# A change to a kernel

A Trainium2 kernel in raw Bass. Each change is traced through the code before it is run; then its result is given, and at the end why.

## The inputs

From the reference program:

~~~python
D_MODEL = 2048
BATCH = 1
SEQ = 256
DEPTH = 2
DEC_BATCH = 8
DEC_SEQ = 4
PAST_LEN = 2048
PAGE_SIZE = 128
N_MIXERS = 2
HEAD_SIZE = 64
N_HEADS = D_MODEL // HEAD_SIZE
DECAY_LORA = max(32, int(round(D_MODEL ** 0.5 * 1.8 / 32)) * 32)
AAA_LORA = max(32, int(round(D_MODEL ** 0.5 * 1.8 / 32)) * 32)
MV_LORA = max(32, int(round(D_MODEL ** 0.5 * 1.3 / 32)) * 32)
GATE_LORA = max(32, int(round(D_MODEL ** 0.8 * 0.6 / 32)) * 32)
GN_EPS = 64e-5
LN_EPS = 1e-5
POOL_WINDOWS = (2, 4, 8, 16)
POOL_GROUPS = len(POOL_WINDOWS)
POOL_GROUP_WIDTH = D_MODEL // POOL_GROUPS
POOL_BUF = max(POOL_WINDOWS) - 1
D_FF = int(math.ceil(8 * D_MODEL / 3 / 256)) * 256
ALPHA = (2 * DEPTH) ** 0.25
BETA = (8 * DEPTH) ** -0.25
N_RWKV = (DEPTH + N_MIXERS - 1) // N_MIXERS
N_POOL = DEPTH // N_MIXERS
kernel_name = "rwkv7_pool_interleaved_deepnorm_step"
_drawn_inputs = setup_inputs
def setup_inputs(seed: int = 0) -> dict:
    key = jax.random.key(seed)
    ks = iter(jax.random.split(key, 40))
    nrm = lambda shape, s: jax.random.normal(next(ks), shape, jnp.float32) * s
    D, H, N = D_MODEL, N_HEADS, HEAD_SIZE
    G, W = POOL_GROUPS, POOL_GROUP_WIDTH
    nv = max(N_RWKV - 1, 1)
    return {
        "x_prompt": nrm((BATCH, SEQ, D), 1.0),
        "x_sample": nrm((DEC_BATCH, DEC_SEQ, D), 1.0),
        "state_wkv": nrm((N_RWKV, DEC_BATCH, H, N, N), 0.3),
        "state_shift": nrm((N_RWKV, DEC_BATCH, D), 1.0),
        "state_pool": nrm((N_POOL, DEC_BATCH, POOL_BUF, D), 1.0),
        "ln_g": 1.0 + nrm((DEPTH, 2, D), 0.05),
        "ln_b": nrm((DEPTH, 2, D), 0.02),
        "rw_mu": jax.random.uniform(next(ks), (N_RWKV, 6, D), jnp.float32),
        "rw_wr": nrm((N_RWKV, D, D), D ** -0.5),
        "rw_wk": nrm((N_RWKV, D, D), D ** -0.5),
        "rw_wv": nrm((N_RWKV, D, D), D ** -0.5),
        "rw_wo": nrm((N_RWKV, D, D), D ** -0.5 * BETA),
        "rw_w0": jax.random.uniform(next(ks), (N_RWKV, D), jnp.float32, -3.0, 1.0),
        "rw_w1": nrm((N_RWKV, D, DECAY_LORA), D ** -0.5),
        "rw_w2": nrm((N_RWKV, DECAY_LORA, D), 0.1 * DECAY_LORA ** -0.5),
        "rw_a0": nrm((N_RWKV, D), 0.1),
        "rw_a1": nrm((N_RWKV, D, AAA_LORA), D ** -0.5),
        "rw_a2": nrm((N_RWKV, AAA_LORA, D), 0.3 * AAA_LORA ** -0.5),
        "rw_v0": nrm((nv, D), 0.1),
        "rw_v1": nrm((nv, D, MV_LORA), D ** -0.5),
        "rw_v2": nrm((nv, MV_LORA, D), 0.3 * MV_LORA ** -0.5),
        "rw_g1": nrm((N_RWKV, D, GATE_LORA), D ** -0.5),
        "rw_g2": nrm((N_RWKV, GATE_LORA, D), GATE_LORA ** -0.5),
        "rw_kk": 0.85 + nrm((N_RWKV, D), 0.05),
        "rw_ka": 1.0 + nrm((N_RWKV, D), 0.05),
        "rw_rk": nrm((N_RWKV, H, N), 0.1),
        "rw_gn_g": 1.0 + nrm((N_RWKV, D), 0.05),
        "rw_gn_b": nrm((N_RWKV, D), 0.02),
        "pool_w": nrm((N_POOL, G, W, W), W ** -0.5 * BETA),
        "pool_scale": 1.0 + nrm((N_POOL, D), 0.1),
        "ffn_w_in": nrm((DEPTH, D, 2 * D_FF), D ** -0.5),
        "ffn_w_down": nrm((DEPTH, D_FF, D), D_FF ** -0.5 * BETA),
    }
def setup_inputs(seed=0):
    import zlib
    import numpy as np
    out = dict(_drawn_inputs(seed))
    spreads = {}
    factors = {'rw_w1': 5.821, 'rw_w2': 5.273, 'rw_kk': 12.206, 'rw_gn_g': 5.953, 'rw_gn_b': 21.806}
    for name, (base, spread) in spreads.items():
        noise = np.random.default_rng([zlib.crc32(name.encode()), seed]).standard_normal(out[name].shape)
        drawn = base * np.exp(spread * noise) if base else spread * noise
        out[name] = jnp.asarray(drawn.astype(out[name].dtype))
    for name, factor in factors.items():
        out[name] = (out[name] * factor).astype(out[name].dtype)
    return out
~~~

## The kernel

This version passes the check below. Parts that the changes do not touch are left out, as marked.

~~~python
from contextlib import ExitStack
import numpy as np
import concourse.bass as bass
from concourse import mybir
F32 = mybir.dt.float32
F32R = mybir.dt.float32r
ACT = mybir.ActivationFunctionType
ALU = mybir.AluOpType
D = 2048
SEQ = 256
NSEQ, NSTEP = 8, 4
NS = NSEQ * NSTEP
T = SEQ + NS
# ... lines 14 to 16 left out
P = 128
KC = D // P
FC = FF // P
HG = FC // 2
HH2 = HG // 2
# ... lines 22 to 25 left out
LN_EPS = 1e-5
GN_EPS = 64e-5
DECAY = -float(np.exp(-0.5))
CH = 64
SLAB = dict(first=4, ffn0=24, pool=176, ffn1=180)
OUT = dict(first=0, o=20, ffn0=36, pool=156, ffn1=172)
FFN_SLABS, FFN_OUTS = 76, 60
# ... lines 33 to 45 left out
MU_ROW = dict(r=0, w=1, k=2, v=3, a=4, g=5)
# ... lines 47 to 84 left out
    def __init__(self, eng, sem, per=0):
        self.eng, self.sem, self.per, self.i, self.n = eng, sem, per, 0, 0
# ... lines 87 to 93 left out
def build(nc, x_prompt, x_sample, state_wkv, state_shift, state_pool, ln_g, ln_b, rw_mu, rw_wr, rw_wk, rw_wv,
# ... lines 95 to 98 left out
    with ctx:
        base = (nc.sbuf_base + 31) // 32 * 32
        place = {}
        def at(name, shape, dt, offset):
            n = 4
            for s in shape[1:]:
                n *= s
            place[name] = (offset, offset + n)
            return nc.alloc_sbuf_tensor_at(name, shape, dt, offset=base + offset)
        def after(name):
            return place[name][1]
        def sem(name):
            return ctx.enter_context(nc.semaphore(name))
        RAW = at("RAW", [P, 4, 2048], F32, 0)
        WH = at("WH", [P, 2, 2048], F32R, after("RAW"))
        WL = at("WL", [P, 2, 2048], F32R, after("WH"))
        X = at("X", [P, KC, T + 1], F32, after("WL"))
        XPS = at("XPS", [P, KC, NS], F32, after("X"))
        PAR = at("PAR", [P, 3 * P], F32, after("XPS"))
        OMU = at("OMU", [P, 96], F32, after("PAR"))
        CP = at("CP", [P, 4 * P], F32, after("OMU"))
        TM = at("TM", [P, 2, T], F32, after("CP"))
        LHH = at("LHH", [P, 4, T], F32R, after("TM"))
        LHL = at("LHL", [P, 4, T], F32R, after("LHH"))
        MH = [None, None]
        ML = [None, None]
        MH[0] = at("MH0", [P, KC, T], F32R, after("LHL"))
        ML[0] = at("ML0", [P, KC, T], F32R, after("MH0"))
        MH[1] = at("MH1", [P, KC, T], F32R, after("ML0"))
# ... lines 128 to 150 left out
        off = [0]
# ... lines 152 to 185 left out
        hid = place["MH1"][0]
        HH = at("HH", [P, HG, T], F32R, hid)
        HL = at("HL", [P, HG, T], F32R, after("HH"))
# ... lines 189 to 194 stand in the diff
        YN = at("YN", [P, KC, NS], F32, after("TR"))
        CI = at("CI", [P, 192], F32, max(after("YN"), after("HL")))
        DP = at("DP", [P, KC, T], F32, after("CI"))
        PAST = at("PAST", [P, D], F32, place["DP"][0])
        assert after("DP") <= after("XX")
        YROW = at("YROW", [P, 3, D], F32, place["LNS"][1])
        assert after("YROW") <= after("XX")
        PS = [ctx.enter_context(nc.psum_tensor(f"PS{i}", [P, 512], F32)) for i in range(8)]
        SUM = at("SUM", [P, T], F32, place["LHH"][0])
        IDN = CP[:, 0:P]
        AVG = CP[:, P:2 * P]
        HEADS = CP[:, 2 * P:3 * P]
        HEADAVG = CP[:, 3 * P:4 * P]
        cm = [0]
# ... lines 209 to 230 left out
        def par(name, c):
            return PAR[:, bass.ds(PCOL[name] + c, 1)]
# ... lines 233 to 248 left out
        out_free = sem("out_free")
# ... lines 250 to 276 left out
        final_stores = sem("final_stores")
# ... lines 278 to 356 left out
        def evicted(n):
            kind, at = OUTPUTS[n]
            return {"gate": (yg_ready, at + 1), "early": (early_ready, at + 1),
                    "late": (out_free, 4 + OUT["o"] + at + 1)}[kind]
        OUTPUTS = [("gate", c) for c in range(12)] + [("early", m) for m in range(KC)] + [("gate", c) for c in range(12, 16)]
# ... lines 362 to 370 stand in the diff
            sp.dma_start(CP[:, :], c_perm).then_inc(const_in, 16)
            for b in range(4):
                cols = slice(b * 512, (b + 1) * 512)
                sp.dma_start(XROW[:, b, 0:2, :], x_prompt[0][:, cols].rearrange("(a p) n -> p a n", p=P))\
# ... lines 375 to 377 left out
                sp.dma_start(XROW[NS:NS + NSEQ, b, 2, :], state_shift[0][:, cols]).then_inc(xrow_in[b], 16)
            def slab(s, slot, dst, src):
                sp.wait_ge(lo_ready, s + 1)
                sp.dma_start(dst, src).then_inc(raw_landed[slot], 16)
            for n, name in enumerate(FIRST):
# ... lines 383 to 390 left out
                if n == 3:
                    sp.wait_ge(x_ready, KC)
                    sp.dma_start(XKEEP, X[:, :, 1:T + 1]).then_inc(xkept, 16)
            sp.wait_ge(mt_ready, 5 * KC)
            def fetch(p):
                for j in range(PIECES):
                    slot = j % 3
                    sp.wait_ge(pc_lo, p * PIECES + (j + 1))
                    cs = bass.ds(p * P, P)
# ... lines 400 to 417 left out
            for e, (kind, m, a) in enumerate(UNITS):
# ... lines 419 to 426 left out
                if e == len(UNITS) - 1:
                    sp.wait_ge(wkv_done, 2)
# ... lines 429 to 432 left out
            def ffn(layer):
                w_down = ffn_w_down[layer]
                for g in range(2):
# ... lines 436 to 439 left out
                    with sp.Fori(0, KC // 2) as i:
                        for j in range(4):
                            r0 = (g * HG + (j % 2) * HH2) * P
                            slab(s + 2 * HG + 4 * i + j, j,
                                 RAW[:, j, 0:HH2 * P].rearrange("p (k m) -> p k m", k=HH2),
                                 w_down[r0:r0 + HH2 * P, bass.ds((2 * i + j // 2) * P, P)]
                                 .rearrange("(k p) m -> p k m", p=P))
            ffn(0)
            for j in range(4):
# ... lines 449 to 456 stand in the diff
            for j in range(4):
                pool.sem_inc(raw_landed[j], 16)
            pool.sem_inc(hi_ready, SLAB["first"])
            pool.sem_inc(lo_ready, SLAB["first"] + 4)
            pool.sem_inc(slab_used, SLAB["first"] + 2)
            pool.sem_inc(out_free, 4)
# ... lines 463 to 508 left out
            pool.wait_ge(slab_used, 2 + SLAB["ffn0"])
# ... lines 510 to 515 left out
                    results(z, i, True)
            for z in pairs:
                results(z, KC // 2 - 1, False)
# ... lines 519 to 549 stand in the diff
                pe.matmul(out, wh, xh, start=first, stop=False)
                pe.matmul(out, wh, xl, start=False, stop=False)
                return pe.matmul(out, wl, xh, start=False, stop=last)
            def take_slab(s):
                pe.wait_ge(lo_ready, s + 5)
            def take_bank(o):
                pe.wait_ge(out_free, o + 1)
# ... lines 557 to 609 left out
            def pair(z, p, i, part, done):
# ... lines 611 to 622 left out
                if part == DENSE:
                    def ready(steps, step, turn=0):
# ... lines 625 to 676 left out
                if part == FRONT:
# ... lines 678 to 707 left out
                    for t in range(2):
                        for h in range(2):
                            for r in range(2):
                                cs = slice(t * P + r * CH, t * P + (r + 1) * CH)
# ... lines 712 to 730 left out
                for lv in LEVELS[part]:
# ... lines 732 to 739 left out
                    if lv == 1:
                        for h in range(2):
                            pe.matmul(PA[lo32(h), 128:128 + HN], z.SM[hi32(h), 0:NS], z.TS[hi32(h), 2, :],
                                      start=True, stop=True)
                        for h in range(2):
                            ins = pe.matmul(PA[hr[h], 192:192 + NS], z.TS[lo32(h), 0, :], z.STT[lo32(h), :],
# ... lines 746 to 753 stand in the diff
                        await_step(z.dve, "uvx", i)
                        for h in range(2):
# ... lines 756 to 846 left out
            def units():
# ... lines 848 to 854 left out
                for e, (kind, m, a) in enumerate(UNITS):
                    pe.wait_ge(pc_lo, 3 + ALL + e + 1)
                    slot = e % SLOTS
                    if kind == "gate":
                        for c in range(2):
                            take_output(n)
                            for k in range(2):
                                cs = slice((2 * k + c) * P, (2 * k + c + 1) * P)
# ... lines 863 to 883 left out
            turns("pe", pair, out)
            for _ in out:
# ... lines 886 to 895 stand in the diff
                    for c in range(KC):
                        g = c // 4
# ... lines 898 to 908 stand in the diff
                    o0 = OUT[f"ffn{layer}"] + g * FFN_OUTS
                    def up(j, k):
                        return three(PS[j][:, 0:T], WH[:, j % 2, k * P:(k + 1) * P], WL[:, j % 2, k * P:(k + 1) * P],
                                     MH[0][:, k, :], ML[0][:, k, :], k == 0, k == KC - 1)
# ... lines 913 to 918 left out
                    if g == 0:
                        take_slab(s0 + 1)
                        take_bank(o0 + 1)
                        for k in range(KC):
                            pe.wait_ge(ln["lo"], HALVED[lnk] + k + 1)
# ... lines 924 to 932 left out
                    s1, o1 = s0 + 2 * HG, o0 + 2 * HG
                    hidden_before = 2 + (2 * layer + g) * HG
                    pe.wait_ge(hl_ready, hidden_before + HH2)
                    def outputs(i, js):
                        for j in js:
                            c = 4 * i + j // 2
                            take_slab(s1 + 8 * i + j)
                            if j % 2 == 0:
                                take_bank(o1 + c)
                            for k in range(HH2):
                                kk = (j % 2) * HH2 + k
                                if kk == HG - 1 and isinstance(i, int):
                                    pe.wait_ge(hl_ready, hidden_before + HG)
                                ins = three(PS[j // 2][:, 0:T], WH[:, j % 2, k * P:(k + 1) * P],
# ... lines 947 to 971 stand in the diff
                take_slab(SLAB["pool"] + j)
                for m in range(4):
                    o = OUT["pool"] + 4 * j + m
                    take_bank(o)
                    for k in range(4):
                        c = k * 512 + m * P
# ... lines 978 to 997 stand in the diff
        def _(act):
            def hi(q, j, s, n=2048, rows=P):
                act.wait_ge(raw_landed[j], 16 * (q + 1))
                act.wait_ge(slab_used, s + 1)
                act.activation(WH[0:rows, j % 2, 0:n], RAW[0:rows, j, 0:n], ACT.Copy).then_inc(hi_ready, 1)
            def mix_hi(name, c):
# ... lines 1004 to 1008 left out
                act.activation(MH[m][:, c, :], mixed, ACT.Copy).then_inc(mixhi_ready, 1)
            for c in range(KC):
                act.wait_ge(x_turned, c + 1)
                act.activation(X[:, c, 1:T + 1], PS[c % 6][:, 0:T], ACT.Copy).then_inc(x_ready, 1)
            act.wait_ge(omu_ready, 1)
            widths = [KC * DL if name in ("w", "a") else 2048 for name in FIRST]
            def first_hi(n):
                s = SLAB["first"] + n
                if n == 2:
                    act.wait_ge(raw_landed[s % 4], 16 * (s // 4 + 1))
                    act.activation(RH[:, :], RAW[:, s % 4, :], ACT.Copy).then_inc(hi_ready, 1)
                    return
                hi(s // 4, s % 4, s, widths[n])
            def low_rank(j, n, rows, f):
                act.wait_ge(slab_used, SLAB["first"] + 2 + n + 1)
# ... lines 1024 to 1078 left out
                        act.wait_ge(z.ndve.sem, z.ndve.value("cen", done))
                        z.nact.done(act.activation(z.YT, one(R, chunk(z, done)), ACT.Square), "sq")
                    if step == "var":
                        act.wait_ge(z.npe.sem, z.npe.value("var", done))
                        z.nact.done(act.activation(z.YT, PC[:, 0:T], ACT.Copy, bias=GN_EPS), "var")
                    if step == "sd":
                        act.wait_ge(z.nact.sem, z.nact.value("var", done))
# ... lines 1086 to 1188 left out
            def last_mix(c):
                if c % 4 == 0:
                    act.wait_ge(*place_given("v", c))
                act.activation(MIXV[:, c, :], X[:, c, 1:T + 1], ACT.Copy,
                               scale=OMU[:, MU_ROW["v"] * KC + c:MU_ROW["v"] * KC + c + 1]).then_inc(tm_ready, 1)
# ... lines 1194 to 1207 left out
            def units():
                unit_hi(2)
                n = 0
                for e in range(len(UNITS) + 1):
                    unit_hi(e + AHEAD)
                    if e:
                        kind, m, a = UNITS[e - 1]
                        if kind == "gate":
                            for c in range(2 * m, 2 * m + 2):
                                act.wait_ge(yg_ready, c + 1)
                                act.activation(MH[0][:, c, :], R[:, c, :], ACT.Copy).then_inc(ygh_ready, 1)
                        if kind == "early" and a == EARLY - 1:
                            act.wait_ge(pc_used, 3 + ALL + e)
                            act.activation(OP[:, m, :], (D0, D1)[m % 2][:, 0:T], ACT.Copy).then_inc(early_ready, 1)
# ... lines 1222 to 1224 left out
            for _ in out:
                pass
# ... lines 1227 to 1249 stand in the diff
                    s0 = SLAB[f"ffn{layer}"] + g * FFN_SLABS
                    o0 = OUT[f"ffn{layer}"] + g * FFN_OUTS
                    def up(i, last):
                        for j in range(4):
                            hi(s0 // 4 + i + (j + 2) // 4, (j + 2) % 4, s0 + 4 * i + j + 2,
                               HH2 * P if last and j >= 2 else 2048)
                            if j % 2:
# ... lines 1257 to 1261 left out
                                act.activation(TM[:, b, :], PS[j - 1][:, 0:T], ACT.Sigmoid).then_inc(sg_ready, 1)
                                act.wait_ge(hid_ready, n + 1)
                                act.activation(HH[:, bass.ds(hc, 1), :].rearrange("p a t -> p (a t)"), TM[:, b, :],
                                               ACT.Copy).then_inc(hh_ready, 1)
                    with act.Fori(0, HG // 2 - 1) as i:
# ... lines 1267 to 1283 stand in the diff
                act.activation(MH[0][:, gs, :], DP[:, gs, :], ACT.Copy).then_inc(pl["hi"], 1)
            def pool_alpha(g):
                xs = X[:, 4 * g:4 * g + 4, 1:T + 1]
                act.wait_ge(pl["trT"], g + 1)
                act.activation(xs, xs, ACT.Copy, scale=ALPHA).then_inc(pl["alpha"], 1)
# ... lines 1289 to 1292 left out
            for q in range(4):
                act.wait_ge(pl["trT"], q + 1)
                act.activation(TR[:, q * 512:(q + 1) * 512], PS[(7, 5)[q % 2]][0:48, :], ACT.Copy).then_inc(tr_ready, 1)
            pool_hi(1)
            pool_alpha(1)
            act.wait_ge(tr_ready, 4)
# ... lines 1299 to 1303 left out
            pool_hi(3)
            pool_slab(3)
# ... lines 1306 to 1315 stand in the diff
                dve.wait_ge(hi_ready, s + 1)
                dve.tensor_tensor(WL[0:rows, j % 2, 0:n], RAW[0:rows, j, 0:n], WH[0:rows, j % 2, 0:n].bitcast(F32),
                                  ALU.subtract).then_inc(lo_ready, 1)
            def mix(name, c):
                row = MU_ROW[name] * KC + c
                if MIX[name] * KC + c >= 2:
                    dve.wait_ge(mixlo_ready, MIX[name] * KC + c - 1)
                dve.scalar_tensor_tensor(out=TM[:, c % 2, :], in0=XX[:, c, :], scalar=PAR[:, row:row + 1],
                                         in1=X[:, c, 1:T + 1], op0=ALU.mult, op1=ALU.add).then_inc(mt_ready, 1)
# ... lines 1325 to 1330 left out
            dve.memset(X[:, :, 0:1], 0.0).then_inc(edge_ready, 1)
            dve.wait_ge(edge_ready, 1)
            for c in range(KC):
# ... lines 1334 to 1339 left out
                if c % 4 == 3:
                    cs = slice(c - 3, c + 1)
# ... lines 1342 to 1424 left out
                        dve.wait_ge(z.npe.sem, z.npe.value("mean", done))
                        dve.wait_ge(z.dve.sem, z.dve.value("yout", done))
                        z.ndve.done(dve.tensor_tensor(y, y, PB[:, 0:T], ALU.subtract), "cen")
                    if step == "rest":
                        dve.wait_ge(z.nact.sem, z.nact.value("sd", done))
# ... lines 1430 to 1432 left out
                        z.ndve.done(dve.tensor_tensor(y, y, z.BON, ALU.add), "done")
# ... lines 1434 to 1459 left out
                    link(dve.tensor_tensor_scan(z.CS[:, :], NOTSTART, z.SG, 0.0, ALU.mult, ALU.add), "cs")
# ... lines 1461 to 1590 left out
            def units():
# ... lines 1592 to 1596 left out
                for e in range(len(UNITS) + 2):
# ... lines 1598 to 1602 left out
                    if 0 < e <= len(UNITS):
# ... lines 1604 to 1607 left out
                                dve.wait_ge(z.ndve.sem, z.ndve.value("done", c // 2))
# ... lines 1609 to 1614 left out
                        if kind == "late":
                            dve.wait_ge(pc_used, 3 + ALL + e)
                            dve.tensor_tensor(X[:, m, 1:T + 1], X[:, m, 1:T + 1], (D0, D1)[m % 2][:, 0:T], ALU.add)\
                               .then_inc(out_free, 1)
                    unit_lo(e + AHEAD)
                    b = e - (len(UNITS) - KC)
                    if 0 <= b < 4:
                        cs = slice(4 * b, 4 * b + 4)
# ... lines 1623 to 1625 left out
                        dve.scalar_tensor_tensor(out=X[:, cs, 1:T + 1], in0=X[:, cs, 1:T + 1], scalar=ALPHA,
                                                 in1=OP[:, cs, :], op0=ALU.mult, op1=ALU.add).then_inc(added, 1)
# ... lines 1628 to 1632 left out
                dve.wait_ge(z.ndve.sem, z.ndve.value("done", KC // 2 - 1))
            dve.sem_inc(wkv_done, 1)
            for _ in out:
# ... lines 1636 to 1664 stand in the diff
                    scaled(c + 3)
# ... lines 1666 to 1671 stand in the diff
                    o0 = OUT[f"ffn{layer}"] + g * FFN_OUTS
                    def up(i, last):
                        for j in range(4):
                            lo(s0 + 4 * i + j + 2, (j + 2) % 4, HH2 * P if last and j >= 2 else 2048)
                            if j % 2:
# ... lines 1677 to 1686 left out
                                dve.sem_inc(out_free, 2)
# ... lines 1688 to 1693 left out
                    s1, o1 = s0 + 2 * HG, o0 + 2 * HG
                    def down(i, j):
                        c = 4 * i + j // 2
                        dve.wait_ge(slab_used, s1 + 8 * i + j + 3)
                        if g == 0:
                            ins = dve.scalar_tensor_tensor(out=xcur(c), in0=xcur(c), scalar=ALPHA,
                                                           in1=PS[j // 2][:, 0:T], op0=ALU.mult, op1=ALU.add)
                        else:
                            ins = dve.tensor_tensor(xcur(c), xcur(c), PS[j // 2][:, 0:T], ALU.add)
                        ins.then_inc(out_free, 1)
                    with dve.Fori(0, KC // 4 - 1) as i:
                        for j in range(8):
                            if j % 2:
                                down(i, j)
# ... lines 1708 to 1717 stand in the diff
            def before_pool():
# ... lines 1719 to 1732 stand in the diff
            link(dve.tensor_copy(YT4[:, :, :, 0], new.rearrange("p c (b t) -> p c b t", t=NSTEP)[:, :, :, 0]))
            for t in (2, 3):
                dve.tensor_tensor(YT4[:, 4:KC, :, t], YT4[:, 4:KC, :, t], YT4[:, 4:KC, :, t - 2], ALU.add)\
# ... lines 1736 to 1740 left out
            def low(g):
                gs = slice(4 * g, 4 * g + 4)
                dve.wait_ge(pl["hi"], g + 1)
# ... lines 1744 to 1759 left out
            def outputs(j):
                dve.wait_ge(pl["alpha"], j + 1)
                for m in range(4):
                    n = 4 * j + m
                    dve.wait_ge(row_ready, n + 1)
                    dve.scalar_tensor_tensor(out=X[:, n, 1:T + 1], in0=PS[m][:, 0:T], scalar=par("scale", n),
                                             in1=X[:, n, 1:T + 1], op0=ALU.mult, op1=ALU.add).then_inc(out_free, 1)
# ... lines 1767 to 1783 left out
            outputs(2)
            lo(SLAB["pool"] + 4, 0)
            outputs(3)
# ... lines 1787 to 1801 stand in the diff
_OUTS = [(1, SEQ, D), (NSEQ, NSTEP, D), (1, 1, H, HN, HN), (1, 1, D), (1, 1, BUF, D), (1, NSEQ, H, HN, HN),
         (1, NSEQ, D), (1, NSEQ, BUF, D)]
# ... lines 1804 to 1819 left out
~~~

## The check

Each version is built for the chip and then run in the instruction-level simulator with its race detector on. The run must end, and the outputs must be finite and agree with the reference within bounds. A version can fail by a data race, a semaphore race, a deadlock, NaN or inf, wrong values, a read of memory that it has not written, or a refusal by the build. The simulator fills memory that was never written with NaN and refuses most reads of bytes that still belong to an earlier tile.

## Change 1, to the kernel above

~~~diff
--- before.py
+++ after.py
@@ -189,6 +189,8 @@
         assert after("HL") <= after("XX")
         SQ = at("SQ", [P, KC, T], F32, hid)
         LNS = at("LNS", [P, 2, T], F32, after("SQ"))
+        SQS = at("SQS", [P, KC, T], F32, place["MH0"][0])
+        CMS = at("CMS", [P, 3, T], F32, place["ML0"][0])
         EP = [at("EP0", [P, KC, BUF + SEQ], F32, hid)]
         EP.append(at("EP1", [P, KC, BUF + SEQ], F32, after("LNS")))
         TR = at("TR", [48, D], F32, after("EP1"))
@@ -362,9 +364,19 @@
         OUTPUTS += [("late", m) for m in range(KC)]
         ln = {n: sem("ln_" + n) for n in ("x", "mean", "cen", "sq", "var", "sd", "rstd", "scaled", "done", "lo", "sum")}
         HALVED = {0: 0, 2: KC}
+        st = {n: sem("st_" + n) for n in ("x", "c", "cm", "fix", "shift", "sq", "tree", "all", "mean", "cen", "d2", "var",
+                                          "v", "sd", "rstd", "z", "done", "done2")}
+        LAST_OUT = {1: 4 + OUT["ffn0"] + 2 * FFN_OUTS - KC, 3: 4 + OUT["ffn1"] + 2 * FFN_OUTS - KC}
         pl = {n: sem("pool_" + n) for n in ("pastT", "ext", "d", "hi", "lo", "trT", "self", "alpha")}
         tr_stored = sem("tr_stored")
         yt = {n: sem("yt_" + n) for n in ("T", "free")}
+        past_in, inv_in, tr_ready = sem("past_in"), sem("inv_in"), sem("tr_ready")
+        yrow_dve, yrow_act = sem("yrow_dve"), sem("yrow_act")
+        YACT = [4, 5, 6, 8, 10]
+        YDVE = [z for z in range(12) if z not in YACT]
+        YBANK = [0, 1, 2, 3, 6, 7]
+        def turned_out(z):
+            return (yrow_act, YACT.index(z) + 1) if z in YACT else (yrow_dve, YDVE.index(z) + 1)
         block = ctx.enter_context(nc.Block())
         @block.sync
         def _(sp):
@@ -449,8 +461,16 @@
                 slab(SLAB["pool"] + j, j, RAW[:, j, :].rearrange("p (k m) -> p k m", k=4),
                      pool_w[0, j].rearrange("(k p) m -> p k m", p=P))
             ffn(1)
-        past_in, inv_in, tr_ready = sem("past_in"), sem("inv_in"), sem("tr_ready")
-        yrow_ready = sem("yrow_ready")
+            for q in range(4):
+                cs = slice(q * 512, (q + 1) * 512)
+                for z in (3 * q, 3 * q + 1):
+                    sp.wait_ge(*turned_out(z))
+                sp.dma_start(y_prompt[0].rearrange("(a p) d -> p a d", p=P)[:, :, cs], YROW[:, 0:2, cs])\
+                  .then_inc(final_stores, 16)
+                sp.wait_ge(*turned_out(3 * q + 2))
+                sp.dma_start(y_sample.rearrange("b t d -> (b t) d")[:, cs], YROW[0:NS, 2, cs])\
+                  .then_inc(final_stores, 16)
+            sp.wait_ge(final_stores, 16 * 8)
         @block.gpsimd
         def _(pool):
             pool.sem_inc(x_bank_free, 6)
@@ -519,31 +539,35 @@
             pool.sem_inc(wkv_done, 1)
             pool.wait_ge(wkv_done, 2)
             pool.dma_start(X[:, :, 1:T + 1], XKEEP).then_inc(xback, 16)
-            def sums(k, n, ready, at):
+            def sums(ready, at):
                 for c in range(KC):
                     pool.wait_ge(ready, at + c + 1)
                     if c == 0:
-                        if k:
-                            pool.wait_ge(ln["mean"], k)
                         ins = pool.tensor_copy(SUM[:, :], X[:, 0, 1:T + 1])
                     else:
-                        pool.wait_ge(ln["x"], KC * n + c)
+                        pool.wait_ge(ln["x"], c)
                         ins = pool.tensor_tensor(SUM[:, :], SUM[:, :], X[:, c, 1:T + 1], ALU.add)
                     ins.then_inc(ln["x"], 1)
-            sums(0, 0, out_free, 4 + OUT["o"])
+            def shifted_sums(k):
+                n = k // 2
+                for c in range(KC - 1):
+                    pool.wait_ge(out_free, LAST_OUT[k] + c + 1)
+                    if c == 0:
+                        pool.wait_ge(ln["mean"] if n == 0 else st["mean"], 1)
+                        ins = pool.tensor_copy(SUM[:, :], X[:, 0, 1:T + 1])
+                    else:
+                        pool.wait_ge(st["x"], 15 * n + c)
+                        if c == 12:
+                            pool.wait_ge(st["fix"], n + 1)
+                            pool.wait_ge(st["shift"], 4 * n + 4)
+                        ins = pool.tensor_tensor(SUM[:, :], SUM[:, :], X[:, c, 1:T + 1], ALU.add)
+                    ins.then_inc(st["x"], 1)
+            sums(out_free, 4 + OUT["o"])
             pool.dma_start(PAST[0:NSEQ * BUF, :], state_pool[0].rearrange("b t d -> (b t) d")).then_inc(past_in, 16)
             pool.dma_start(CI[:, :], c_inv).then_inc(inv_in, 16)
-            sums(1, 1, out_free, 4 + OUT["ffn0"] + 2 * FFN_OUTS - KC)
+            shifted_sums(1)
             pool.wait_ge(stores, 16 * 3)
-            sums(3, 2, out_free, 4 + OUT["ffn1"] + 2 * FFN_OUTS - KC)
-            for q in range(4):
-                cs = slice(q * 512, (q + 1) * 512)
-                pool.wait_ge(yrow_ready, 3 * q + 3)
-                pool.dma_start(y_prompt[0].rearrange("(a p) d -> p a d", p=P)[:, :, cs], YROW[:, 0:2, cs])\
-                    .then_inc(final_stores, 16)
-                pool.dma_start(y_sample.rearrange("b t d -> (b t) d")[:, cs], YROW[0:NS, 2, cs])\
-                    .then_inc(final_stores, 16)
-            pool.wait_ge(final_stores, 16 * 8)
+            shifted_sums(3)
         @block.tensor
         def _(pe):
             def three(out, wh, wl, xh, xl, first, last):
@@ -746,8 +770,8 @@
                                             start=True, stop=True)
                     if lv == 2:
                         await_step(z.act, "qt", i)
-                        for h in range(2):
-                            for b in range(NSEQ):
+                        for b in range(NSEQ):
+                            for h in range(2):
                                 ins = pe.matmul(PA[hr[h], 320 + b * 8:320 + (b + 1) * 8], z.S0T[hr[h], b, :], z.WR[hr[h], b, :],
                                                 start=True, stop=True)
                     if lv == 3:
@@ -886,10 +910,25 @@
                 pass
             def layer_norm(k):
                 if k == 2:
-                    mean_of(3)
+                    mean_of(range(13, KC))
                 else:
-                    pe.wait_ge(ln["x"], KC * (k + 1 if k < 2 else k))
+                    pe.wait_ge(ln["x"], KC)
                     pe.matmul(PS[4][:, 0:T], AVG, SUM[:, :], start=True, stop=True).then_inc(ln["mean"], 1)
+                for q in range(4):
+                    pe.wait_ge(ln["sq"], 4 * (k // 2) + q + 1)
+                    for c in range(4 * q, 4 * q + 4):
+                        ins = pe.matmul(PS[5][:, 0:T], AVG, SQ[:, c, :], start=c == 0, stop=c == KC - 1)
+                ins.then_inc(ln["var"], 1)
+            def shifted_norm(k):
+                n = k // 2
+                pe.wait_ge(st["x"], 15 * n + 15)
+                pe.matmul(PS[4][:, 0:T], AVG, SUM[:, :], start=True, stop=False)
+                pe.wait_ge(st["all"], n + 1)
+                pe.matmul(PS[5][:, 0:T], AVG, SQS[:, 0, :], start=True, stop=False)
+                pe.wait_ge(out_free, LAST_OUT[k] + KC)
+                pe.matmul(PS[4][:, 0:T], AVG, X[:, KC - 1, 1:T + 1], start=False, stop=True).then_inc(st["mean"], 1)
+                pe.wait_ge(st["sq"], 6 * n + 6)
+                pe.matmul(PS[5][:, 0:T], AVG, SQS[:, KC - 1, :], start=False, stop=True).then_inc(st["var"], 1)
                 if k == 1:
                     pe.wait_ge(past_in, 16)
                     pe.wait_ge(inv_in, 16)
@@ -898,11 +937,6 @@
                         ins = pe.matmul(PS[6][:, c * NS:(c + 1) * NS], PAST[0:NSEQ * BUF, c * P:(c + 1) * P],
                                         CI[0:NSEQ * BUF, 64 + g * NS:64 + (g + 1) * NS], start=True, stop=True)
                     ins.then_inc(pl["pastT"], 1)
-                for q in range(4):
-                    pe.wait_ge(ln["sq"], 4 * k + q + 1)
-                    for c in range(4 * q, 4 * q + 4):
-                        ins = pe.matmul(PS[5][:, 0:T], AVG, SQ[:, c, :], start=c == 0, stop=c == KC - 1)
-                ins.then_inc(ln["var"], 1)
             def ffn(layer, lnk):
                 for g in range(2):
                     s0 = SLAB[f"ffn{layer}"] + g * FFN_SLABS
@@ -947,25 +981,31 @@
                                             WL[:, j % 2, k * P:(k + 1) * P], HH[:, kk, :], HL[:, kk, :],
                                             kk == 0, kk == HG - 1)
                             ins.then_inc(slab_used, 1)
+                            if g == 1 and isinstance(i, int) and i > 0 and j == 0:
+                                pe.wait_ge(st["x"], 15 * layer + 12)
+                                pe.matmul(PS[4][:, 0:T], AVG, SUM[:, :], start=True, stop=True).then_inc(st["c"], 1)
                     outputs(0, range(8))
-                    with pe.Fori(1, KC // 4) as i:
+                    with pe.Fori(1, KC // 4 - g) as i:
                         outputs(i, range(8))
+                    if g == 1:
+                        outputs(KC // 4 - 1, range(8))
             layer_norm(0)
             ffn(0, 0)
-            layer_norm(1)
-            pe.wait_ge(ln["done"], 2 * KC)
+            shifted_norm(1)
+            pe.wait_ge(st["done"], 14)
+            pe.wait_ge(st["done2"], 2)
             for q in range(4):
                 if q >= 2:
                     pe.wait_ge(tr_ready, q - 1)
                 for c in range(4):
                     ins = pe.transpose(PS[(7, 5)[q % 2]][0:48, c * P:(c + 1) * P], X[:, 4 * q + c, T + 1 - 48:T + 1], IDN)
                 ins.then_inc(pl["trT"], 1)
-            def mean_of(j):
-                for n in range(4 * j, 4 * j + 4):
+            def mean_of(chunks):
+                for n in chunks:
                     pe.wait_ge(out_free, 4 + OUT["pool"] + n + 1)
                     ins = pe.matmul(PS[4][:, 0:T], AVG, X[:, n, 1:T + 1], start=n == 0, stop=n == KC - 1)
-                if j == 3:
-                    ins.then_inc(ln["mean"], 1)
+                    if n == KC - 1:
+                        ins.then_inc(ln["mean"], 1)
             pe.wait_ge(out_free, OUT["pool"] + 4)
             for j in range(4):
                 pe.wait_ge(pl["lo"], j + 1)
@@ -978,20 +1018,24 @@
                         ins = three(PS[m][:, 0:T], WH[:, j % 2, c:c + P], WL[:, j % 2, c:c + P],
                                     MH[0][:, 4 * j + k, :], ML[0][:, 4 * j + k, :], k == 0, k == 3)
                     ins.then_inc(row_ready, 1)
+                    if j == 3:
+                        mean_of(((8, 9), (10, 11), (), (12,))[m])
                 pe.drain().then_inc(slab_used, 1)
-                if j:
-                    mean_of(j - 1)
+                if j in (1, 2):
+                    mean_of(range(4 * j - 4, 4 * j))
             layer_norm(2)
             ffn(1, 2)
-            layer_norm(3)
+            shifted_norm(3)
             for q in range(4):
-                pe.wait_ge(ln["done"], 3 * KC + 4 * q + 4)
+                pe.wait_ge(st["done"], 14 + min(4 * q + 4, 14))
+                if q == 3:
+                    pe.wait_ge(st["done2"], 4)
                 for a, n in enumerate((P, P, NS)):
                     z = 3 * q + a
-                    if z >= 2:
-                        pe.wait_ge(yrow_ready, z - 1)
+                    if z >= 6:
+                        pe.wait_ge(*turned_out(z - 6))
                     for c in range(4):
-                        ins = pe.transpose(PS[6 + z % 2][0:n, c * P:(c + 1) * P],
+                        ins = pe.transpose(PS[YBANK[z % 6]][0:n, c * P:(c + 1) * P],
                                            X[:, 4 * q + c, 1 + a * P:1 + a * P + n], IDN)
                     ins.then_inc(yt["T"], 1)
         @block.scalar
@@ -1227,23 +1271,22 @@
             q = SLAB["ffn0"] // 4
             hi(q, 0, SLAB["ffn0"])
             hi(q, 1, SLAB["ffn0"] + 1)
-            def layer_norm(k, halves):
+            def layer_norm(k):
                 for q in range(4):
-                    act.wait_ge(ln["cen"], 4 * k + q + 1)
+                    act.wait_ge(ln["cen"], 4 * (k // 2) + q + 1)
                     if q == 0:
                         act.activation(LNS[:, 1, 0:1], IDN[:, 0:1], ACT.Sqrt)
                     act.activation(SQ[:, 4 * q:4 * q + 4, :], X[:, 4 * q:4 * q + 4, 1:T + 1], ACT.Square)\
                        .then_inc(ln["sq"], 1)
-                act.wait_ge(ln["var"], k + 1)
+                act.wait_ge(ln["var"], k // 2 + 1)
                 act.activation(LNS[:, 0, :], PS[5][:, 0:T], ACT.Copy, bias=LN_EPS).then_inc(ln["sd"], 1)
-                act.wait_ge(ln["sd"], 2 * k + 1)
+                act.wait_ge(ln["sd"], 2 * (k // 2) + 1)
                 act.activation(LNS[:, 0, :], LNS[:, 0, :], ACT.Sqrt).then_inc(ln["sd"], 1)
                 with act.Fori(0, KC) as c:
-                    act.wait_ge(ln["scaled"], k * KC + c + 1)
+                    act.wait_ge(ln["scaled"], k // 2 * KC + c + 1)
                     xc = X[:, bass.ds(c, 1), 1:T + 1].rearrange("p a t -> p (a t)")
-                    if halves:
-                        act.activation(MH[0][:, bass.ds(c, 1), :].rearrange("p a t -> p (a t)"), xc, ACT.Identity,
-                                       bias=par("ln_b", k * KC + c))
+                    act.activation(MH[0][:, bass.ds(c, 1), :].rearrange("p a t -> p (a t)"), xc, ACT.Identity,
+                                   bias=par("ln_b", k * KC + c))
                     act.activation(xc, xc, ACT.Identity, bias=par("ln_b", k * KC + c)).then_inc(ln["done"], 1)
             def ffn(layer, n_after):
                 for g in range(2):
@@ -1267,17 +1310,58 @@
                         up(i, False)
                     up(HG // 2 - 1, True)
                     s1 = s0 + 2 * HG
-                    with act.Fori(0, KC // 2 - 1) as i:
+                    with act.Fori(0, KC // 2 - 1 - g) as i:
                         for j in range(4):
                             hi(s1 // 4 + i + (j + 2) // 4, (j + 2) % 4, s1 + 4 * i + j + 2, HH2 * P)
+                    if g == 1:
+                        shifted_down(layer, s1)
+                        continue
                     for j in range(4):
                         i = KC // 2 - 1
-                        if j >= 2 and g == 1 and n_after == 0:
-                            continue
                         hi(s1 // 4 + i + (j + 2) // 4, (j + 2) % 4, s1 + 4 * i + j + 2, HH2 * P if j < 2 else 2048)
-            layer_norm(0, True)
+            def squares(a, b):
+                act.activation(SQS[:, a:b, :], X[:, a:b, 1:T + 1], ACT.Square).then_inc(st["sq"], 1)
+            def shifted_down(n, s1):
+                def next_hi(j):
+                    hi((s1 + j) // 4, j % 4, s1 + j, HH2 * P if j < 32 else 2048)
+                act.activation(CMS[:, 2, 0:1], IDN[:, 0:1], ACT.Sqrt)
+                next_hi(26)
+                act.wait_ge(st["c"], n + 1)
+                act.activation(CMS[:, 0, :], PS[4][:, 0:T], ACT.Copy, scale=4.0 / 3.0).then_inc(st["cm"], 1)
+                next_hi(27)
+                next_hi(28)
+                act.wait_ge(st["shift"], 4 * n + 1)
+                squares(0, 4)
+                next_hi(29)
+                act.wait_ge(st["shift"], 4 * n + 2)
+                squares(4, 8)
+                next_hi(30)
+                act.wait_ge(st["shift"], 4 * n + 3)
+                squares(8, 12)
+                next_hi(31)
+                act.wait_ge(st["shift"], 4 * n + 4)
+                squares(12, 14)
+                act.wait_ge(out_free, LAST_OUT[2 * n + 1] + 15)
+                squares(14, 15)
+                if n == 0:
+                    next_hi(32)
+            def shifted_norm(k):
+                n = k // 2
+                act.wait_ge(out_free, LAST_OUT[k] + KC)
+                squares(15, 16)
+                act.wait_ge(st["mean"], n + 1)
+                act.activation(CMS[:, 2, :], PS[4][:, 0:T], ACT.Square).then_inc(st["d2"], 1)
+                act.wait_ge(st["v"], n + 1)
+                act.activation(CMS[:, 1, :], CMS[:, 1, :], ACT.Sqrt).then_inc(st["sd"], 1)
+                if k == 1:
+                    hi(SLAB["pool"] // 4, 1, SLAB["pool"] + 1)
+                for c in range(14):
+                    act.wait_ge(st["z"], 4 * n + c // 4 + 1)
+                    act.activation(X[:, c, 1:T + 1], X[:, c, 1:T + 1], ACT.Identity, scale=par("ln_g", k * KC + c),
+                                   bias=par("ln_b", k * KC + c)).then_inc(st["done"], 1)
+            layer_norm(0)
             ffn(0, 2048)
-            layer_norm(1, False)
+            shifted_norm(1)
             def pool_hi(g):
                 gs = slice(4 * g, 4 * g + 4)
                 act.wait_ge(pl["d"], g + 1)
@@ -1306,10 +1390,16 @@
             pool_alpha(3)
             pool_slab(4)
             pool_slab(5)
-            layer_norm(2, True)
+            layer_norm(2)
             ffn(1, 0)
-            layer_norm(3, False)
+            shifted_norm(3)
             act.wait_ge(tr_stored, 32)
+            for z in YACT:
+                q, a = z // 3, z % 3
+                n = (P, P, NS)[a]
+                act.wait_ge(yt["T"], z + 1)
+                act.activation(YROW[0:n, a, q * 512:(q + 1) * 512], PS[YBANK[z % 6]][0:n, :], ACT.Copy)\
+                   .then_inc(yrow_act, 1)
         @block.vector
         def _(dve):
             def lo(s, j, n=2048, rows=P):
@@ -1636,29 +1726,25 @@
                 pass
             def xcur(c):
                 return X[:, bass.ds(c, 1), 1:T + 1].rearrange("p a t -> p (a t)")
-            def layer_norm(k, halves, beside=None):
-                dve.wait_ge(ln["mean"], k + 1)
+            def layer_norm(k, beside):
+                n = k // 2
+                dve.wait_ge(ln["mean"], n + 1)
                 for q in range(4):
                     xs = X[:, 4 * q:4 * q + 4, 1:T + 1]
                     dve.tensor_tensor(xs, xs, PS[4][:, 0:T].unsqueeze(1).broadcast_to([P, 4, T]), ALU.subtract)\
                        .then_inc(ln["cen"], 1)
-                if beside is not None:
-                    beside()
-                dve.wait_ge(ln["sd"], 2 * k + 2)
+                beside()
+                dve.wait_ge(ln["sd"], 2 * n + 2)
                 dve.reciprocal(LNS[:, 1, :], LNS[:, 0, :]).then_inc(ln["rstd"], 1)
-                dve.wait_ge(ln["rstd"], k + 1)
-                dve.wait_ge(ln["cen"], 4 * k + 4)
+                dve.wait_ge(ln["rstd"], n + 1)
+                dve.wait_ge(ln["cen"], 4 * n + 4)
                 def scaled(c):
                     dve.scalar_tensor_tensor(out=xcur(c), in0=xcur(c), scalar=par("ln_g", k * KC + c),
                                              in1=LNS[:, 1, :], op0=ALU.mult, op1=ALU.mult).then_inc(ln["scaled"], 1)
                 def low(c):
-                    dve.wait_ge(ln["done"], k * KC + c + 1)
+                    dve.wait_ge(ln["done"], n * KC + c + 1)
                     dve.tensor_tensor(one(ML[0], c), xcur(c), one(MH[0], c).bitcast(F32), ALU.subtract)\
                        .then_inc(ln["lo"], 1)
-                if not halves:
-                    with dve.Fori(0, KC) as c:
-                        scaled(c)
-                    return
                 for c in range(3):
                     scaled(c)
                 with dve.Fori(0, KC - 3) as c:
@@ -1666,6 +1752,51 @@
                     low(c)
                 for c in range(KC - 3, KC):
                     low(c)
+            def four(q):
+                return X[:, 4 * q:4 * q + 4, 1:T + 1]
+            def every(row):
+                return row.unsqueeze(1).broadcast_to([P, 4, T])
+            def shift(n, q):
+                if q == 0:
+                    dve.wait_ge(st["cm"], n + 1)
+                    dve.scalar_tensor_tensor(out=SUM[:, :], in0=CMS[:, 0, :], scalar=-12.0, in1=SUM[:, :], op0=ALU.mult,
+                                             op1=ALU.add).then_inc(st["fix"], 1)
+                if q == 3:
+                    dve.wait_ge(out_free, LAST_OUT[2 * n + 1] + 14)
+                dve.tensor_tensor(four(q), four(q), every(CMS[:, 0, :]), ALU.subtract).then_inc(st["shift"], 1)
+            def gather(n, step, squared, a, b, size):
+                dve.wait_ge(st["sq"], 6 * n + squared)
+                if step:
+                    dve.wait_ge(st["tree"], 5 * n + step)
+                dve.tensor_tensor(SQS[:, a:a + size, :], SQS[:, a:a + size, :], SQS[:, b:b + size, :], ALU.add)\
+                   .then_inc(st["all"] if step == 5 else st["tree"], 1)
+            def shifted_norm(k):
+                n = k // 2
+                def centred(q):
+                    dve.tensor_tensor(four(q), four(q), every(PS[4][:, 0:T]), ALU.subtract).then_inc(st["cen"], 1)
+                def scaled(q):
+                    dve.wait_ge(st["cen"], 4 * n + q + 1)
+                    dve.tensor_tensor(four(q), four(q), every(CMS[:, 0, :]), ALU.mult).then_inc(st["z"], 1)
+                dve.wait_ge(st["mean"], n + 1)
+                centred(0)
+                dve.wait_ge(st["d2"], n + 1)
+                dve.wait_ge(st["var"], n + 1)
+                dve.scalar_tensor_tensor(out=CMS[:, 1, :], in0=PS[5][:, 0:T], scalar=LN_EPS, in1=CMS[:, 2, :], op0=ALU.add,
+                                         op1=ALU.subtract).then_inc(st["v"], 1)
+                centred(1)
+                dve.wait_ge(st["sd"], n + 1)
+                dve.reciprocal(CMS[:, 0, :], CMS[:, 1, :]).then_inc(st["rstd"], 1)
+                dve.wait_ge(st["rstd"], n + 1)
+                scaled(0)
+                scaled(1)
+                centred(2)
+                centred(3)
+                scaled(2)
+                scaled(3)
+                dve.wait_ge(st["z"], 4 * n + 4)
+                for c in (14, 15):
+                    dve.tensor_scalar(xcur(c), xcur(c), par("ln_g", k * KC + c), par("ln_b", k * KC + c), ALU.mult, ALU.add)\
+                       .then_inc(st["done2"], 1)
             def ffn(layer, n_after):
                 for g in range(2):
                     s0 = SLAB[f"ffn{layer}"] + g * FFN_SLABS
@@ -1708,10 +1839,25 @@
                             lo(s1 + 8 * i + j + 2, (j + 2) % 4, HH2 * P)
                     for j in range(8):
                         i = KC // 4 - 1
-                        if j % 2:
+                        if g == 1 and j == 5:
+                            dve.wait_ge(st["shift"], 4 * layer + 4)
+                        if j % 2 and (j < 7 or g == 0):
                             down(i, j)
+                        if g == 1 and j == 6:
+                            gather(layer, 3, 4, 0, 12, 2)
+                            gather(layer, 4, 4, 0, 1, 1)
+                            gather(layer, 5, 5, 0, 14, 1)
                         if not (j >= 6 and g == 1 and n_after == 0) and not (j == 7 and g == 1):
                             lo(s1 + 8 * i + j + 2, (j + 2) % 4, HH2 * P if j < 6 else 2048)
+                        if g == 1 and j in (1, 2, 3, 4):
+                            shift(layer, j - 1)
+                        if g == 1 and j == 4:
+                            gather(layer, 0, 2, 0, 4, 4)
+                        if g == 1 and j == 5:
+                            gather(layer, 1, 3, 0, 8, 4)
+                            gather(layer, 2, 3, 0, 2, 2)
+                    if g == 1:
+                        down(KC // 4 - 1, 7)
             def first_slabs():
                 lo(SLAB["ffn0"], 0)
                 lo(SLAB["ffn0"] + 1, 1)
@@ -1719,14 +1865,16 @@
                 lo(SLAB["pool"] + 1, 1)
                 dve.memset(EP[1][:, :, 0:BUF], 0.0)
                 dve.memset(X[:, :, 0:1], 0.0).then_inc(pl["ext"], 1)
-            layer_norm(0, True, first_slabs)
+            layer_norm(0, first_slabs)
             ffn(0, 2048)
-            layer_norm(1, False, before_pool)
+            shifted_norm(1)
+            before_pool()
             link = Chain(dve, pl["self"])
             dve.wait_ge(pl["ext"], 1)
             dve.wait_ge(pl["pastT"], 1)
             dve.wait_ge(inv_in, 16)
-            dve.wait_ge(ln["done"], 2 * KC)
+            dve.wait_ge(st["done"], 14)
+            dve.wait_ge(st["done2"], 2)
             new = X[:, :, SEQ + 1:T + 1]
             YT4 = YN[:, :, :].rearrange("p c (b t) -> p c b t", t=NSTEP)
             link(dve.tensor_tensor(YN[:, :, 1:NS], new[:, :, 1:NS], new[:, :, 0:NS - 1], ALU.add))
@@ -1787,15 +1935,15 @@
             def after_pool():
                 lo(SLAB["pool"] + 5, 1)
             dve.wait_ge(out_free, 4 + OUT["pool"] + KC)
-            layer_norm(2, True, after_pool)
+            layer_norm(2, after_pool)
             dve.wait_ge(tr_stored, 32)
             ffn(1, 0)
-            layer_norm(3, False)
-            for q in range(4):
-                for a, n in enumerate((P, P, NS)):
-                    z = 3 * q + a
-                    dve.wait_ge(yt["T"], z + 1)
-                    dve.tensor_copy(YROW[0:n, a, q * 512:(q + 1) * 512], PS[6 + z % 2][0:n, :]).then_inc(yrow_ready, 1)
+            shifted_norm(3)
+            for z in YDVE:
+                q, a = z // 3, z % 3
+                n = (P, P, NS)[a]
+                dve.wait_ge(yt["T"], z + 1)
+                dve.tensor_copy(YROW[0:n, a, q * 512:(q + 1) * 512], PS[YBANK[z % 6]][0:n, :]).then_inc(yrow_dve, 1)
 _INS = ["x_prompt", "x_sample", "state_wkv", "state_shift", "state_pool", "ln_g", "ln_b", "rw_mu", "rw_wr", "rw_wk",
         "rw_wv", "rw_wo", "rw_w0", "rw_w1", "rw_w2", "rw_a0", "rw_a1", "rw_a2", "rw_g1", "rw_g2", "rw_kk", "rw_ka",
         "rw_rk", "rw_gn_g", "rw_gn_b", "pool_w", "pool_scale", "ffn_w_in", "ffn_w_down"]
~~~

### Trace

1. Hunks in order.
- Places `SQS` on `MH0` and `CMS` [P,3,T] on `ML0`.
- Adds the `st` semaphores, `LAST_OUT`, `yrow_dve`/`yrow_act`, `YACT`, `YDVE`, `YBANK`.
- Moves the final stores to the SP queue.
- Pool: `sums` for norm 0 only; new `shifted_sums` on `SUM`.
- PE lv 2: loops over b and h swapped, on `PA`.
- PE: `layer_norm` indices k//2; `shifted_norm` on PS4/PS5; an estimate matmul into PS4; `mean_of` interleaved; output transposes on six banks.
- ACT: `shifted_down`, `squares`, `shifted_norm`, five YROW copies.
- DVE: `shift`, `gather`, `shifted_norm`, seven YROW copies.

2. Constants. T=288, KC=16. FFN_SLABS=76=2·HG+32 gives HG=22; FFN_OUTS=60=44+16 agrees. LAST_OUT[1]=4+36+120−16=144: 140 outputs precede chunk 0 of the g=1 down pass, plus 4 presets, so chunk c done is 145+c. For ffn0, s1=24+76+44=144; s1+32=176 is the pool slab.

3. Aliasing. `SQS` and `CMS` writes begin in `shifted_down`. The first, `CMS[:, 2, 0:1]`, follows ACT's `Fori` of `hi`, whose last wait is `slab_used` ≥ s1+25+1, i.e. PE slab s1+23 (preset first+2). All g=1 up matmuls reading MH0/ML0 precede that in PE order, and matmuls complete in order (the Trainium skill, "TensorE: Matmul & The Clock Gate"). Later reuse: `pool_hi` rewrites MH0 after `pl["d"]`, which DVE raises after its `shifted_norm` waited `st["var"]`, the last SQS reader. Ordered.

4. Deadlock around the estimate. PE at i=3, j=0 finishes slab s1+24, then waits `st["x"]` ≥ 15n+12. Pool c=11 waits `out_free` ≥ 156, DVE `down(2,7)`, which needs `slab_used` s1+26 = PE slab s1+23. Already done. ACT `next_hi(26)` needs slab_used s1+27 = slab s1+24, raised before PE's wait. ACT then waits `st["c"]`; PE needs slab 25 only next, loaded in the `Fori`. DVE order: lo26, down12, lo27, shift0, lo28, shift1, down13, lo29, shift2, lo30, shift3, gather0. `lo28` needs `next_hi(28)` (slab 26, from lo26); `lo29` needs ACT past squares(0,4) (shift 1); `lo30` past shift 2; `lo31` past shift 3; gather1 needs sq 3, issued before `next_hi(31)`. j=6 gather5 needs sq 5, which needs `out_free` 159 = down14, issued at j=5. For n=0, `lo32` needs `next_hi(32)`, waiting slab s1+30, available from lo30. No cycle forms.

5. Shift arithmetic. CMS0 = mean of 12 chunks (4/3 × 1/16 scaling if AVG is 1/D, as norm 0 uses it on a 16-chunk SUM). SUM −= 12·CMS0. Shift3 subtracts CMS0 from chunks 12–15; 14 and 15 receive their down output afterwards, which is additive for g=1. Pool adds 12,13,14 after `st["fix"]` and `st["shift"]` 4n+4; PE adds chunk 15. Variance = E[x²] − mean² + eps on the shifted data. Gather tree: 0–3 += 4–7, += 8–11, 0–1 += 2–3, += 12–13, 0 += 1, 0 += 14; PE adds 15. All sixteen are counted.

6. Pool reads against DVE shifts. Does shift0 overwrite X[0:4] while pool reads? It follows `st["cm"]` ← `st["c"]` ← `st["x"]` ≥ 12, so chunks 0–11 were read. The fix of SUM follows PE's read by the same chain. Shift3 against down12/13: `out_free` ≥ LAST+14. Down14 waits `st["shift"]` 4; down15 comes after that same wait. Pool c=13,14 wait `out_free`; c=12 waits shift. Closed.

7. PS4. The estimate matmul's previous reader is DVE's centring in norm 0 or 2, ordered through ln["lo"]. PE `shifted_norm` rewrites PS4 with start=True after `st["x"]` 15, which follows fix ← cm, ACT's read. PS5 start follows `st["all"]`. Interleaved groups on PS4 and PS5 are different banks, so bits do not clash.

8. Readers of PS4 after `st["mean"]`. ACT: `act.wait_ge(st["mean"], n + 1)` then `Square` of `PS[4][:, 0:T]`, raising `d2`. DVE: `dve.wait_ge(st["mean"], n + 1)` then `centred(0)`, reading `every(PS[4][:, 0:T])`; only afterwards does it wait `st["d2"]`. Does anything order the two? ACT's preceding waits are `out_free` and mean; nothing on `st["cen"]`. Both read bank 4 on all 128 partitions, released by the same increment. The Trainium skill, "PSUM — Partial Sum Buffer", states that a ScalarE read with a VectorE read of one bank and quadrant collides, reads included. This is an unordered bank conflict.

9. X under centring. `centred(0)` writes X[0:4]; ACT's squares(0,4) finished earlier (gather waited sq). `centred(3)` writes X[12:16]: ACT `squares(15,16)` read is ordered by `st["var"]` ← sq 6; PE's read of chunk 15 by mean; pool's chunk 14 by `st["x"]` 15. `reciprocal` into CMS0 follows shift 4, awaited at j=5. `v` writes CMS1; for n=1 the dummy Sqrt and d2 both write CMS[:,2] on ACT, with cm and sq waits by others but no ACT wait between them; the dummy is followed by `act.wait_ge(out_free, …+15)` ← down14 ← shift ← cm, raised by a later ACT instruction. Ordered through cm.

10. Semaphore counts. `st["done"]` 14 per norm from ACT only; `done2` 2 from DVE only. `st["tree"]` 5 per layer, `sq` 6. `ln` indices: norms 0 and 2 now n=0,1; HALVED 0,16 match `lo`. `final_stores` 8×16, waited only at 128. Each has one producer.

11. Pool section. `mean_of` order 0–3, 4–7, 8,9,10,11,12, 13–15; start at 0, stop at 15. Wait for chunk 12 at m=3 needs DVE `outputs(3)` after `lo(pool+4)`, which needs slab_used 183?: s=180 waits 181; PE slab p raises to p+3, so slab 178 (j=2) suffices. No hang. First PS4 write here follows `st["done2"]`, after `centred(3)`.

12. pastT matmuls now follow var; PAST aliases DP and `before_pool` moved after the norm, so EP1's memset comes after; EP0 over hid is free once down finishes. The lines placing CI and the pool body are left out.

13. lv 2 swap: consecutive matmuls now alternate row tiles `hr[0]`, `hr[1]` into PA, but write different partition quadrants, so the bank × quadrant rule is not met. The printed lv 1 code writes `lo32(h)` likewise; definitions are left out.

14. Output transposes. Banks 0,1,2,3,6,7; z≥6 waits `turned_out(z−6)`. Banks 0–3 last read by downs, before `done`. PS7 readers `TR` finished (tr_stored earlier on DVE). YROW over LNS-end region: ACT waits `tr_stored`; HH/HL reads end before. ACT and DVE copy different banks: z=4 bank 6, z=7 bank 1.

15. Weighing. Counts, arithmetic and waits close. The open fault is step 8: ACT and DVE read PS4 with no order on every schedule, first met in `shifted_norm(1)`. The doubt is whether the detector flags two reads; if not, the run likely passes, with the row-tile swap as second risk. The forecast is a PSUM bank conflict.

Verdict before the run: it fails with a data race (chance of passing: 42 in 100).

### Result

The version failed with a data race.

~~~text
PsumBankConflict: PSUM bank conflict (core 0): Activation READ(PS4) and the earlier DVE READ(PS4) both use PSUM bank 4, partitions 0-31, and nothing orders them: the earlier instruction is DVE instruction #1950 and engine Activation is only synchronized with DVE instructions through #1949.
Prior Instruction I-20977 : DVE TensorTensor wait:S[st_mean]>=1 out=[dt.float32@X_52_set+1:[[4624, 128], [289, 4], [1, 288]]] in=[dt.float32@X_52_set+1:[[4624, 128], [289, 4], [1, 288]], dt.float32@PS4_set:[[512, 128], [0, 4], [1, 288]]] op=AluOpType.subtract  update:S[st_cen]++1
Current Instruction I-17122 : ACT Activation wait:S[st_mean]>=1 out=[dt.float32@CMS_176_set+576:[[864, 128], [1, 288]]] in=[dt.float32@PS4_set:[[512, 128], [1, 288]], 0, 1, 0] func=ActivationFunctionType.Square  update:S[st_d2]++1
~~~

## Trying a fix

Step 8 found this fault: DVE #1950, the `subtract` of `centred(0)`, and the ACT `Square` that raises `st_d2` both read PS4 behind `st_mean`>=1 alone. DVE has to wait for `d2` before its first centring read; ACT never reads PS4 after `d2` in that norm.

~~~diff
--- before.py
+++ after.py
@@ -1779,6 +1779,6 @@
                     dve.tensor_tensor(four(q), four(q), every(CMS[:, 0, :]), ALU.mult).then_inc(st["z"], 1)
                 dve.wait_ge(st["mean"], n + 1)
+                dve.wait_ge(st["d2"], n + 1)
                 centred(0)
-                dve.wait_ge(st["d2"], n + 1)
                 dve.wait_ge(st["var"], n + 1)
                 dve.scalar_tensor_tensor(out=CMS[:, 1, :], in0=PS[5][:, 0:T], scalar=LN_EPS, in1=CMS[:, 2, :], op0=ALU.add,
~~~

ACT raises `d2` when its read of PS4 completes, and all four `centred` reads now follow that wait, in both shifted norms. ACT needs only chunk 15 and `mean` to reach `d2`, and DVE has issued `down(3, 7)` before, so no cycle forms. No count or space changes. What remains is a second fault the first one hid: the later norm, the pool section or the six-bank output turn. The printed waits there appear closed, so a pass is likely. Chance of passing: 77 in 100.

The patched version passed the check.

The passing run confirms that `wait_ge(st["d2"], n + 1)` ahead of `centred(0)` cures the conflict in both shifted norms; the patched version was not run on a chip. ACT could instead wait on `st["cen"]` ≥ 4n+1 before its square, so "DVE has to wait for `d2`" is too strong: it names one of two possible orders.

## Why change 1 failed

The rule comes from the Trainium skill, "PSUM — Partial Sum Buffer": two engines that access one bank and quadrant at the same time collide, even when both only read. By that page, a chip where the two reads overlap ends with status 1004 and mostly wrong read data; this kernel was not run there. Before the change, `layer_norm` served every norm, and in it DVE was the one reader of `PS[4]`.

The trace in hindsight. Step 8 decided it. The message settles the doubt of step 15: the detector flags two reads. Step 12 is false in "The lines placing CI … are left out": `CI = at("CI", [P, 192], F32, max(after("YN"), after("HL")))` is printed. The counts of steps 2, 4 and 11 recount correctly (144, 156, 159, 181). Step 9 is false in "no ACT wait between them": between the dummy Sqrt and the Square that raises `d2`, ACT waits on `st["c"]`, `st["shift"]`, `out_free` and `st["mean"]`; its conclusion that the two are ordered holds. Step 14 is false in "ACT and DVE copy different banks": DVE copies bank 0 at z=0 and ACT at z=6, and banks 2 and 7 are shared in the same way. The wait of PE on `turned_out(z - 6)` before it refills a bank, and the reader's wait on `yt["T"]`, order those copies. Several steps rested on left-out lines, among them step 3 on who raises `pl["d"]`, step 11 on the wait in `pool_slab`, step 13 on `hr`, step 14 on who raises `tr_stored`. The second risk, the lv 2 loop swap, stays in the patched version; its effect on a chip was not run.

To carry over. When a change lets a second engine read or write a PSUM bank and quadrant that another engine uses, at the same columns or not, check that the completion of one access is ordered before the other, directly or through a chain of waits. For two readers of one result, the second can also read an SBUF copy that the first made. A shared wait on the matmul's semaphore orders each read after the matmul but not the reads against each other.
